# A change to a kernel

A Trainium2 kernel in raw Bass. Each change is traced through the code before it is run; then its result is given, and at the end why.

## The inputs

From the reference program:

~~~python
D_MODEL = 2048
BATCH = 1
SEQ = 256
DEPTH = 1
DEC_BATCH = 8
DEC_SEQ = 1
PAST_LEN = 2048
PAGE_SIZE = 128
N_META = 16
GLA_HEADS = 4
GLA_DK = 128
GLA_DV = 256
GLA_RANK = 16
GLA_TAU = 16.0
GLA_CHUNK = 64
SWA_HEADS = 16
SWA_KV_HEADS = 4
SWA_GROUP = SWA_HEADS // SWA_KV_HEADS
SWA_HD = 64
WINDOW = 128
D_FF = 5632
EPS = 1e-6
GLA_QK = GLA_HEADS * GLA_DK
GLA_V = GLA_HEADS * GLA_DV
SWA_Q = SWA_HEADS * SWA_HD
SWA_KV = SWA_KV_HEADS * SWA_HD
SPLITS = (GLA_QK, GLA_QK, GLA_V, GLA_V, GLA_RANK, SWA_Q, SWA_KV, SWA_KV, D_MODEL, D_MODEL)
IN_PROJ = 2 * GLA_QK + 2 * GLA_V + GLA_RANK + SWA_Q + 2 * SWA_KV + 2 * D_MODEL
kernel_name = "hybrid_gla_swa_macaron_meta_step"
F32 = jnp.float32
_drawn_inputs = setup_inputs
def setup_inputs(seed: int = 0) -> dict:
    key = jax.random.key(seed)
    ks = jax.random.split(key, 32)
    WB = min(WINDOW, PAST_LEN)
    def nrm(k, shape, scale):
        return jax.random.normal(k, shape, F32) * scale
    def gain(k, shape):
        return 1.0 + 0.02 * jax.random.normal(k, shape, F32)
    return {
        "x_prompt": nrm(ks[0], (BATCH, SEQ, D_MODEL), 1.0),
        "x_sample": nrm(ks[1], (DEC_BATCH, DEC_SEQ, D_MODEL), 1.0),
        "cache_meta_k": nrm(ks[2], (DEPTH, DEC_BATCH, N_META, SWA_KV_HEADS, SWA_HD), 1.0),
        "cache_meta_v": nrm(ks[3], (DEPTH, DEC_BATCH, N_META, SWA_KV_HEADS, SWA_HD), 1.0),
        "cache_win_k": nrm(ks[4], (DEPTH, DEC_BATCH, WB, SWA_KV_HEADS, SWA_HD), 1.0),
        "cache_win_v": nrm(ks[5], (DEPTH, DEC_BATCH, WB, SWA_KV_HEADS, SWA_HD), 1.0),
        "state_gla": nrm(ks[6], (DEPTH, DEC_BATCH, GLA_HEADS, GLA_DK, GLA_DV), 1.0),
        "meta_tokens": nrm(ks[7], (N_META, D_MODEL), 1.0),
        "ffn1_norm": gain(ks[8], (DEPTH, D_MODEL)),
        "ffn1_w_in": nrm(ks[9], (DEPTH, D_MODEL, 2 * D_FF), D_MODEL ** -0.5),
        "ffn1_w_out": nrm(ks[10], (DEPTH, D_FF, D_MODEL), D_FF ** -0.5),
        "mix_norm": gain(ks[11], (DEPTH, D_MODEL)),
        "w_in": nrm(ks[12], (DEPTH, D_MODEL, IN_PROJ), D_MODEL ** -0.5),
        "gla_a_up": nrm(ks[13], (DEPTH, GLA_RANK, GLA_QK), GLA_RANK ** -0.5),
        "gla_a_bias": nrm(ks[14], (DEPTH, GLA_QK), 0.1),
        "gla_out_norm": gain(ks[15], (DEPTH, GLA_V)),
        "w_gla_o": nrm(ks[16], (DEPTH, GLA_V, D_MODEL), GLA_V ** -0.5),
        "swa_sinks": nrm(ks[17], (DEPTH, SWA_HEADS), 0.5),
        "w_swa_o": nrm(ks[18], (DEPTH, SWA_Q, D_MODEL), SWA_Q ** -0.5),
        "gate_bias": nrm(ks[19], (DEPTH, 2 * D_MODEL), 0.1),
        "w_out": nrm(ks[20], (DEPTH, D_MODEL, D_MODEL), D_MODEL ** -0.5),
        "ffn2_norm": gain(ks[21], (DEPTH, D_MODEL)),
        "ffn2_w_in": nrm(ks[22], (DEPTH, D_MODEL, 2 * D_FF), D_MODEL ** -0.5),
        "ffn2_w_out": nrm(ks[23], (DEPTH, D_FF, D_MODEL), D_FF ** -0.5),
        "final_norm": gain(ks[24], (D_MODEL,)),
    }
def setup_inputs(seed=0):
    import zlib
    import numpy as np
    out = dict(_drawn_inputs(seed))
    spreads = {}
    factors = {'ffn1_norm': 4.987,
     'gla_out_norm': 59.653,
     'swa_sinks': 64.0,
     'gate_bias': 4.288,
     'ffn2_norm': 21.479,
     'final_norm': 22.479,
     'cache_meta_k': 5.456,
     'cache_meta_v': 4.177,
     'w_swa_o': 3.311}
    for name, (base, spread) in spreads.items():
        noise = np.random.default_rng([zlib.crc32(name.encode()), seed]).standard_normal(out[name].shape)
        drawn = base * np.exp(spread * noise) if base else spread * noise
        out[name] = __import__('jax').numpy.asarray(drawn.astype(out[name].dtype))
    for name, factor in factors.items():
        out[name] = (out[name] * factor).astype(out[name].dtype)
    return out
~~~

## The kernel

This version passes the check below. Parts that the changes do not touch are left out, as marked.

~~~python
from contextlib import ExitStack
import numpy as np
import concourse.bass as bass
from concourse import mybir
ALU = mybir.AluOpType
ACT = mybir.ActivationFunctionType
AX = mybir.AxisListType
F32 = mybir.dt.float32
F32R = mybir.dt.float32r
P = 128
D = 2048
DFF = 5632
KD = D // P
FT = DFF // P
CH = 4
FC = FT // CH
NP_, NS, NM = 256, 8, 16
TR = NP_ + NS
TA = TR + NM
M0 = TR
GH, DK, DV, RANK = 4, 128, 256, 16
# ... lines 22 to 25 left out
NH, HD, WIN = 16, 64, 128
# ... lines 27 to 29 left out
FFN_PAIRS = CH * (FC + KD // 2)
# ... lines 31 to 40 left out
N_PAIRS = FFN2 + FFN_PAIRS
GQ, GK, GV, SQ, SK, SV, KDUP = 0, 4, 8, 16, 24, 26, 28
def build_layer(nc, t):
    ctx = ExitStack()
    with ctx:
        def sb(name, shape, dt=F32):
            return ctx.enter_context(nc.sbuf_tensor(name, shape, dt))
        def sem(name):
            return ctx.enter_context(nc.semaphore(name))
# ... lines 50 to 60 left out
        hT = sb("hT", [P, KD, TA])
        proj = sb("proj", [P, 32, TA])
        rstd = sb("rstd", [P, TA])
# ... lines 64 to 67 left out
        ones = sb("ones", [P, P])
        ident = sb("ident", [P, P])
        gains = sb("gains", [P, 4, KD])
# ... lines 71 to 80 left out
        eps = sb("eps", [P, 1])
        warm = sb("warm", [P, 1])
# ... lines 83 to 93 left out
        acc, sq, std = (at(TA * i, TA) for i in range(5, 8))
        acc2, sq2 = act_a, b_n
# ... lines 96 to 107 left out
        pT_more = [proj[:, 12:14].rearrange("p a t -> p (a t)")[:, 0:512], proj[:, KDUP:KDUP + 2].rearrange("p a t -> p (a t)")[:, 0:512]]
        vm_sparse = proj[:, 9, 0:256].rearrange("p (f j g m) -> p f j g m", f=2, j=4, g=2)
# ... lines 110 to 128 left out
        v_win = proj[:, SK:SK + NS, 0:256]
        v_meta_s = at(512, 256)
        spl, mnz, scan_keep = proj[:, 0:GH, :], proj[:, GH:2 * GH, :], proj[:, 2 * GH, :]
        mask_f = proj[:, 9:12, 0:256]
        a_smp = bc[:, :, NP_:TR]
        km_decay, tab = hT[:, 0:GH, M0:TA], hT[:, GH:2 * GH, M0:TA]
        to_end, before, to_half, half_before, total = tab[:, :, 0:4], tab[:, :, 4:8], tab[:, :, 8:10], tab[:, :, 12:14], tab[:, :, 10:11]
# ... lines 136 to 139 left out
        S_meta, S = at(2112, GH, DV), at(3136, GH, DV)
        oT = proj[:, 8:16, 0:TR]
        SLOT = (1, 0, 2)
        S0 = R[:, 2112:2112 + 3 * GH * DV].rearrange("p (n h v) -> p n h v", n=3, h=GH)
        osq = [proj[:, 0:4, 0:TR], at(5216, 4, TR)]
# ... lines 145 to 150 stand in the diff
        merged, merged_b = proj[:, 0:8, 0:TR], at(0, 8, TR)
        bank = [ctx.enter_context(nc.psum_tensor(f"bank{i}", [P, 512], F32)) for i in range(8)]
        raw_loaded = [sem("raw_loaded0"), sem("raw_loaded1")]
        hi_split, lo_split = sem("hi_split"), sem("lo_split")
        slab_done, bank_free = sem("slab_done"), sem("bank_free")
        gains_loaded = sem("gains_loaded")
        x_loaded = [sem(f"x_loaded{i}") for i in range(4)]
        consts_loaded, tables_loaded = sem("consts_loaded"), sem("tables_loaded")
        eps_set, acc_zero, sq_done, acc_done = sem("eps_set"), sem("acc_zero"), sem("sq_done"), sem("acc_done")
        sq2_done, acc2_done = sem("sq2_done"), sem("acc2_done")
        xhi_done, xlo_done = sem("xhi_done"), sem("xlo_done")
        sumsq_done, std_done, rstd_done = sem("sumsq_done"), sem("std_done"), sem("rstd_done")
        sig_done, acta_done, s_done, shi_done, slo_done = (
            sem(n) for n in ("sig_done", "acta_done", "s_done", "shi_done", "slo_done"))
        gahi_done, galo_done, gad_done, gadT_done = (
            sem(n) for n in ("gahi_done", "galo_done", "gad_done", "gadT_done"))
        kv_out, kdup_done, vtr_done, vtok_done = (sem(n) for n in ("kv_out", "kdup_done", "vtr_done", "vtok_done"))
        scores_done, sc_done, soft_step, exp_done = (
            sem(n) for n in ("scores_done", "sc_done", "soft_step", "exp_done"))
        p_ready, ptr_done, pT_done, so_done, sohi_done, solo_done = (
            sem(n) for n in ("p_ready", "ptr_done", "pT_done", "so_done", "sohi_done", "solo_done"))
        meta_set = sem("meta_set")
        mtr_done, pm_done, sparse_zero, sparse_done, pm_zero = (
            sem(n) for n in ("mtr_done", "pm_done", "sparse_zero", "sparse_done", "pm_zero"))
        kwin_loaded, kmeta_loaded, vwin_loaded, vlast_loaded, vrow_loaded, vmeta_loaded, knew_done, qpad_done = (
            sem(n) for n in ("kwin_loaded", "kmeta_loaded", "vwin_loaded", "vlast_loaded", "vrow_loaded", "vmeta_loaded", "knew_done", "qpad_done"))
        swa_pe, swa_act, swa_dve, wink_out, winv_out = (sem(n) for n in ("swa_pe", "swa_act", "swa_dve", "wink_out", "winv_out"))
        scan_loaded, bias_loaded = sem("scan_loaded"), sem("bias_loaded")
        z_done, prep_act, prep_dve, tab_done, sml_done = (
            sem(n) for n in ("z_done", "prep_act", "prep_dve", "tab_done", "sml_done"))
        aup_zero, mask_step, masks_done = sem("aup_zero"), sem("mask_step"), sem("masks_done")
        own_step, pad_zero = sem("own_step"), sem("pad_zero")
        km_done, kq_diff, kq_exp, kq_mul, lev_pe, att_done = (
            sem(n) for n in ("km_done", "kq_diff", "kq_exp", "kq_mul", "lev_pe", "att_done"))
        meta_tr, meta_tok, smeta_pe, smeta_done, vt_pe, vt_done, kt_pe, kt_done, sfin_pe, sfin_done, o_pe, o_out = (
            sem(n) for n in ("meta_tr", "meta_tok", "smeta_pe", "smeta_done", "vt_pe", "vt_done", "kt_pe", "kt_done",
                             "sfin_pe", "sfin_done", "o_pe", "o_out"))
        state_out, nv_tr, nv_zero, nv_hi, nv_lo = (
            sem(n) for n in ("state_out", "nv_tr", "nv_zero", "nv_hi", "nv_lo"))
        s0_loaded = [sem(f"s0_loaded{i}") for i in range(3)]
        s0_stored = [sem(f"s0_stored{i}") for i in range(3)]
        rhi_done, rlo_done, r_sum = sem("rhi_done"), sem("rlo_done"), sem("r_sum")
        n_pick, n_vbc, n_decay, n_state, n_o, n_oT = (
            sem(n) for n in ("n_pick", "n_vbc", "n_decay", "n_state", "n_o", "n_oT"))
        r_sig, siga_done = sem("r_sig"), sem("siga_done")
        r_done = sem("r_done")
        on_sq, on_add, on_sum, on_std, on_rs, on_w, on_g, ohi_done, olo_done = (
# ... lines 198 to 204 stand in the diff
            return src, (slice(64 * jp, 64 * jp + 64), slice(8 + 2 * g, 10 + 2 * g), slice(blk * WIN, blk * WIN + WIN))
        def decode_out(gp, jp, dst):
            d = dst[64 * jp:64 * jp + 64, 8:16, NP_:TR].rearrange("p (g a j) b -> p a b g j", g=2, a=2)[:, gp]
            s = bank[2][64 * gp:64 * gp + 64, 0:2 * (P + 8)].rearrange("p (g x) -> p g x", g=2)[:, :, 0:P].rearrange(
# ... lines 209 to 212 left out
        def cast(a, like):
            return a.broadcast_to(list(like.shape))
        def half_slab(a):
            return a.rearrange("p (x c) -> p x c", x=2)
        b_tok, k_T, q_T = bc[:, :, 0:NP_], proj[:, GK:GK + GH, 0:NP_], proj[:, GQ:GQ + GH, 0:NP_]
# ... lines 218 to 225 left out
        def diffs(dve, lev):
            out = kq[KQ_OF[lev]]
            if lev <= L64:
# ... lines 229 to 231 left out
                dve.tensor_tensor(o, cast(mid, o), halves_of(b_tok, B, 0), ALU.subtract).then_inc(kq_diff, 1)
                if lev < L64:
                    o = halves_of(out, B, 1)
                    dve.tensor_tensor(o, halves_of(b_tok, B, 1), cast(mid, o), ALU.subtract).then_inc(kq_diff, 1)
            elif lev == L128:
                o, b = (a.rearrange("p h (n c) -> p h n c", n=NB) for a in (out, b_tok))
                dve.tensor_tensor(o[:, :, 0:2], cast(to_half.unsqueeze(3), o[:, :, 0:2]), b[:, :, 0:2],
                                   ALU.subtract).then_inc(kq_diff, 1)
                dve.tensor_tensor(o[:, :, 2:4], b[:, :, 2:4], cast(half_before.unsqueeze(3), o[:, :, 2:4]),
                                   ALU.add).then_inc(kq_diff, 1)
            else:
                o, b = (a.rearrange("p h (n c) -> p h n c", n=NB) for a in (out, b_tok))
                if lev == END:
                    dve.tensor_tensor(o, cast(to_end.unsqueeze(3), o), b, ALU.subtract).then_inc(kq_diff, 1)
                else:
                    dve.tensor_tensor(o, b, cast(before.unsqueeze(3), o), ALU.add).then_inc(kq_diff, 1)
        def decays(act, lev):
            out = kq[KQ_OF[lev]]
            act.wait_ge(kq_diff, DIFFS[lev])
            if lev == L64:
                act.activation(halves_of(out, CP, 0), halves_of(out, CP, 0), ACT.Exp, scale=1.0 / TAU).then_inc(kq_exp, 1)
                act.activation(halves_of(out, CP, 1), halves_of(b_tok, CP, 1), ACT.Exp, scale=1.0 / TAU).then_inc(kq_exp, 1)
            else:
                act.activation(out, out, ACT.Exp, scale=1.0 / TAU).then_inc(kq_exp, 1)
# ... lines 256 to 283 left out
        def place(dve, lev):
            dve.wait_ge(lev_pe, lev + 1)
            for tt in range(2):
                src = bank[BANKS[lev][tt]][:].rearrange("p (h t) -> p h t", h=GH)
                dst = att[tt][:, :, 0:P]
                if lev == D_:
                    dve.tensor_tensor(dst, src, cast(ident[:].unsqueeze(1), dst), ALU.mult).then_inc(att_done, 1)
                else:
                    dve.wait_ge(att_done, ATTS[lev - 1])
                    dve.copy_predicated(dst, cast(masks[:, lev - L1].unsqueeze(1), dst), src).then_inc(att_done, 1)
# ... lines 294 to 297 left out
        def _(sp):
            def load_slab(src, half, b, kt, first=False):
                if not first:
                    sp.wait_ge(lo_split, 2 * half + b - 1)
                sp.dma_start(raw[:, b, 0:kt * P], src).then_inc(raw_loaded[b], 16)
            def load_pairs(w, half0, pairs, kt, i0=0):
                with sp.Fori(i0, pairs) as i:
                    for b in range(2):
                        load_slab(w[bass.ds(i, 1), b], half0 + i, b, kt)
            def load_tokens(q):
                sp.dma_start(hT[:, 4 * q:4 * q + 4, :], t["xT"][:, 4 * q:4 * q + 4, :]).then_inc(x_loaded[q], 16)
            sp.dma_start(gains[:], t["gains"]).then_inc(gains_loaded, 16)
# ... lines 310 to 314 left out
            for dst, name in ((ones, "c_ones"), (ident, "c_ident"), (gbias, "gbias"),
# ... lines 316 to 318 left out
                if name == "a_up":
                    sp.wait_ge(aup_zero, 1)
                sp.dma_start(dst[:] if name != "a_up" else dst, t[name]).then_inc(consts_loaded, 16)
            sp.dma_start(a_up[RANK:2 * RANK], t["a_up"]).then_inc(consts_loaded, 16)
            sp.dma_start(sinks[:], t["sinks"].partition_broadcast(P)).then_inc(consts_loaded, 16)
            sp.dma_start(ga_raw, t["w_ga"]).then_inc(tables_loaded, 16)
            sp.dma_start(scan_keep, t["c_scan"]).then_inc(scan_loaded, 16)
            def ffn(w_in, w_out, half0, first=False):
                for c in range(CH):
                    h = half0 + c * (FC + KD // 2)
# ... lines 329 to 331 left out
            sp.dma_start(dist[:, 0:P], t["c_dist1"][:, 0:P]).then_inc(tables_loaded, 16)
            sp.dma_start(dist[:, P:P + NM], t["c_dist1"][:, 2 * P:]).then_inc(tables_loaded, 16)
            sp.dma_start(dist0, t["c_dist0"]).then_inc(tables_loaded, 16)
# ... lines 335 to 338 left out
            sp.wait_ge(so_done, 4)
            sp.wait_ge(kv_out, 32)
            sp.wait_ge(knew_done, 1)
            sp.dma_start(v_win[VROWS:WIN - 1], t["v_cache"][VROWS:WIN - 1]).then_inc(vlast_loaded, 16)
# ... lines 343 to 345 left out
            load_pairs(t["w_merge"][0:6], GATE_B, 6, KD)
            for n in range(4):
                load_slab(t["w_merge"][12 + n:13 + n, 0], GATE_B2 + n // 2, n % 2, KD)
            load_pairs(t["w_merge"][6:12], MERGE1, 6, KD)
            for n in range(4):
# ... lines 351 to 363 stand in the diff
            sp.wait_ge(state_out, 16)
            for b in range(3):
                sp.wait_ge(s0_stored[b], 16 * len(range(b, NS, 3)))
        @block.gpsimd
        def _(pool):
            pool.memset(eps[:], EPS).then_inc(eps_set, 1)
            pool.memset(a_up, 0.0).then_inc(aup_zero, 1)
            def zero_acc(r):
                if r:
                    pool.wait_ge(sumsq_done, r)
                pool.memset(acc, 0.0).then_inc(acc_zero, 1)
                pool.wait_ge(acc_zero, r + 1)
            def add_square(h, n_sq, T, tiles=1):
                pool.tensor_tensor(sq[:, 0:T], h, h, ALU.mult).then_inc(sq_done, 1)
                pool.wait_ge(sq_done, n_sq)
                pool.tensor_tensor(acc[:, 0:T], acc[:, 0:T], sq[:, 0:T], ALU.add).then_inc(acc_done, tiles)
            zero_acc(0)
            for m in range(0, KD, 2):
                pool.wait_ge(x_loaded[m // 4], 16)
# ... lines 383 to 392 stand in the diff
            def make_mask(i):
                B = 1 << i
                f = mask_f[:, i % 3, 0:P]
                second = f.rearrange("p (n x c) -> p n x c", x=2, c=B)[:, :, 1, :]
                n = P // (2 * B)
# ... lines 398 to 411 left out
            residual_squares(1, SWA_IN - KD // 2, TA)
            pool.wait_ge(prep_dve, 9)
            pool.memset(proj[:, 9, 0:256], 0.0).then_inc(sparse_zero, 1)
            pool.memset(p_meta, 0.0).then_inc(pm_zero, 1)
            pool.wait_ge(bank_free, 2 * GLA_IN)
            pool.dma_start(t["kvT"][:, :, 0:WIN], proj[:, SK:SK + 4, NP_ - WIN:NP_]).then_inc(kv_out, 16)
            pool.dma_start(t["kvT"][:, :, WIN:], proj[:, SK:SK + 4, M0:TA]).then_inc(kv_out, 16)
# ... lines 419 to 460 left out
            for j in range(8):
                if j >= 4:
                    pool.wait_ge(on_g, j - 3)
                pool.tensor_tensor(rsum[:, j % 4], y3_hi[:, j].bitcast(F32), y3_lo[:, j].bitcast(F32),
                                   ALU.add).then_inc(r_sum, 1)
                pool.wait_ge(r_sum, j + 1)
# ... lines 467 to 481 stand in the diff
                act.wait_ge(raw_loaded[b], 16 * (half + 1))
                if not first:
                    act.wait_ge(slab_done, 2 * half + b - 1)
                act.activation(w_hi[:, b, 0:kt * P], raw[:, b, 0:kt * P], ACT.Copy).then_inc(hi_split, 1)
# ... lines 486 to 493 stand in the diff
            def ffn(half0, f0, s_hi, T, r, r_next=None, x_next=None, kt_after=KD):
                for c in range(CH):
                    h0 = half0 + c * (FC + KD // 2)
                    def inner(i, kt_next, last_inner=False, first=False):
                        half, f = h0 + i, f0 + c * FC + i
                        split_hi(half + 1, 0, kt_next)
                        if first:
                            root(r, T)
                        act.wait_ge(bank_free, 2 * half + 1)
# ... lines 503 to 506 left out
                        act.activation(s_hi[:, bass.ds(i, 1), 0:T], s32[:, 0:T], ACT.Copy).then_inc(shi_done, 1)
# ... lines 508 to 511 left out
                    with act.Fori(1 if c == 0 else 0, FC - 1) as i:
                        inner(i, KD)
                    inner(FC - 1, FC, last_inner=True)
                    h1 = h0 + FC
                    last = c == CH - 1
                    def outer(i, kt_next, split=True):
                        for b in range(2):
                            tile_first = isinstance(i, int)
                            if split and not tile_first:
                                split_hi(h1 + i + 1, b, kt_next)
# ... lines 522 to 527 stand in the diff
                        outer(i, FC)
                    outer(KD // 2 - 1, kt_after, split=h1 + KD // 2 < N_PAIRS)
            act.wait_ge(gains_loaded, 16)
            for m in range(KD):
                act.wait_ge(x_loaded[m // 4], 16)
# ... lines 533 to 539 left out
            act.activation(ga_hi, ga_w, ACT.Copy).then_inc(gahi_done, 1)
            act.activation(ga_rest, ga_zero, ACT.Copy).then_inc(gahi_done, 1)
            root(1, TA)
            for n in range(12):
# ... lines 544 to 548 left out
                if n == 3:
                    act.wait_ge(prep_act, 4)
                    act.activation(spl, spl, ACT.Exp, scale=-1.0).then_inc(prep_act, 1)
                    act.wait_ge(prep_act, 5)
                    act.activation(spl, spl, ACT.Ln, bias=1.0).then_inc(prep_act, 1)
                if n == 7:
                    act.wait_ge(prep_dve, 9)
                    act.wait_ge(tab_done, 13)
                    act.activation(km_decay, km_decay, ACT.Exp, scale=1.0 / TAU).then_inc(sml_done, 1)
                    act.activation(a_smp, a_smp, ACT.Exp, scale=1.0 / TAU).then_inc(sml_done, 1)
                    act.activation(total, to_end[:, :, 0:1], ACT.Exp, scale=1.0 / TAU).then_inc(sml_done, 1)
            act.wait_ge(bank_free, 2 * GLA_IN)
            for a in range(2):
                for b in range(2):
                    src, dst = proj[64 * a:64 * a + 64, SK:SK + 2], proj[64 * b:64 * b + 64, KDUP + a:KDUP + 4:2, :]
                    act.activation(dst[:, :, META], src[:, :, M0:TA], ACT.Copy).then_inc(kdup_done, 1)
                    for kc in range(2):
                        act.activation(dst[:, :, CHUNK[kc]], src[:, :, kc * P:kc * P + P], ACT.Copy).then_inc(kdup_done, 1)
            act.wait_ge(sparse_zero, 1)
            for g in range(2):
                src = proj[64 * g:64 * g + 64, SV:SV + 2, M0:TA]
                for f in range(2):
                    dst = vm_sparse[64 * g:64 * g + 64, f, :, g]
                    act.activation(dst, cast(src[:, f:f + 1], dst), ACT.Copy).then_inc(sparse_done, 1)
# ... lines 573 to 579 left out
            def move_meta(u):
                if u % 2:
# ... lines 582 to 586 left out
                    for j in range(4):
                        rows = slice(32 * j, 32 * j + 32)
                        act.activation(p_meta[rows, j], bank[META_BANK[u // 2]][rows, 0:P], ACT.Copy).then_inc(pm_done, 1)
            def move_pT(u):
# ... lines 591 to 593 left out
                for kc in range(u // 2 % 2 + 1):
                    act.activation(pT_of(u, kc), bank[6 + kc][:], ACT.Copy).then_inc(pT_done, 1)
# ... lines 596 to 645 left out
            for e in range(24):
# ... lines 647 to 708 left out
                if e == 13:
# ... lines 710 to 713 left out
                    act.activation(v_split.rearrange("p (a b) -> p a b", a=8),
                                   ones[:].unsqueeze(1).broadcast_to([P, 8, P]), ACT.Copy,
                                   scale=0.0).then_inc(nv_zero, 1)
# ... lines 717 to 737 left out
            for u in range(NS):
# ... lines 739 to 742 left out
                for h in range(GH):
                    act.activation(S0[:, SLOT[u % 3], h], S0[:, SLOT[u % 3], h], ACT.Copy, scale=a_smp[:, h, u:u + 1]).then_inc(n_decay, 1)
                if u:
                    act.wait_ge(n_o, u)
                    act.activation(oT[:, :, NP_ + u - 1], bank[3][:, 0:8], ACT.Copy).then_inc(n_oT, 1)
                split_hi(half + 1, b, KD)
                act.wait_ge(bank_free, 2 * half + b + 1)
                gate_b(8 + u)
            act.wait_ge(n_o, NS)
            act.activation(oT[:, :, NP_ + NS - 1], bank[3][:, 0:8], ACT.Copy).then_inc(n_oT, 1)
# ... lines 753 to 756 left out
            for h in range(GH):
                half, b = GATE_B + 4 + h // 2, h % 2
                split_hi(half + 1, b, KD)
                if h == 0:
                    act.wait_ge(s0_stored[2], 16 * 2)
                    for g in range(GH):
                        act.wait_ge(on_sum, g + 1)
                        act.activation(ostd[:, g], bank[2 + g][:, 0:TR], ACT.Sqrt, bias=eps[:, 0:1],
                                       scale=1.0 / DV).then_inc(on_std, 1)
                if h:
                    for q in range(2 * h - 2, 2 * h):
                        act.wait_ge(on_g, q + 1)
                        act.activation(y3_hi[:, q], ow[:, q % 4], ACT.Copy).then_inc(ohi_done, 1)
                act.wait_ge(bank_free, 2 * half + b + 1)
                gate_b(4 + h)
            for n in range(4):
                half, b = GATE_B2 + n // 2, n % 2
                split_hi(half + 1, b, KD)
                if n == 0:
                    for q in range(2 * GH - 2, 2 * GH):
                        act.wait_ge(on_g, q + 1)
                        act.activation(y3_hi[:, q], ow[:, q % 4], ACT.Copy).then_inc(ohi_done, 1)
                act.wait_ge(bank_free, 2 * half + b + 1)
                act.activation(gate_last[n], gate_last[n], ACT.Sigmoid, bias=gbias[:, 1, n:n + 1]).then_inc(sigb_done, 1)
            with act.Fori(0, 6) as i:
                for b in range(2):
                    split_hi(MERGE1 + i + 1, b, KD)
            def merged_hi(k0, k1, n):
                act.wait_ge(merged_done, n)
                m = merged[:, k0:k1] if k0 < 8 else merged_b[:, k0 - 8:k1 - 8]
                act.activation(x_hi[:, k0:k1, 0:TR], m, ACT.Copy).then_inc(mhi_done, 1)
# ... lines 788 to 796 left out
            with act.Fori(0, KD // 2 - 1) as i:
                for b in range(2):
                    split_hi(W_OUT + i + 1, b, KD)
                    act.wait_ge(bank_free, 2 * (W_OUT + i) + b + 1)
                    tile_hi(2, bass.ds(2 * i + b, 1), y3_hi, TR)
            for b in range(2):
                act.wait_ge(bank_free, 2 * FFN2 - 1 + b)
# ... lines 804 to 810 stand in the diff
                dve.wait_ge(hi_split, 2 * half + b + 1)
                dve.tensor_tensor(w_lo[:, b, 0:kt * P], raw[:, b, 0:kt * P], w_hi[:, b, 0:kt * P].bitcast(F32),
                                  ALU.subtract).then_inc(lo_split, 1)
            def tile_lo(r, m, x, T, n):
                dve.wait_ge(xhi_done, n)
                dve.scalar_tensor_tensor(x[1][:, m, 0:T], hT[:, m, 0:T], gains[:, r, m],
                                         x[0][:, m, 0:T].bitcast(F32), ALU.mult, ALU.subtract).then_inc(xlo_done, 1)
            def inverse(r, T):
                dve.wait_ge(std_done, r + 1)
                dve.reciprocal(rstd[:, 0:T], std[:, 0:T]).then_inc(rstd_done, 1)
                dve.wait_ge(rstd_done, r + 1)
            def ffn(half0, f0, s_hi, s_lo, T, r, r_next=None, x_next=None, kt_after=KD):
                for c in range(CH):
                    h0 = half0 + c * (FC + KD // 2)
                    def inner(i, kt_next, last_inner=False, first=False):
                        half, f = h0 + i, f0 + c * FC + i
                        if first:
                            split_lo(half + 1, 0, kt_next)
                            inverse(r, T)
                        dve.wait_ge(slab_done, 2 * half + 1)
                        dve.tensor_tensor(a_n[:, 0:T], bank[0][:, 0:T], rstd[:, 0:T], ALU.mult).then_inc(bank_free, 1)
# ... lines 832 to 836 left out
                        dve.tensor_tensor(b_n[:, 0:T], bank[1][:, 0:T], rstd[:, 0:T], ALU.mult).then_inc(bank_free, 1)
                        dve.wait_ge(bank_free, 2 * half + 2)
# ... lines 839 to 843 left out
                        dve.tensor_tensor(s_lo[:, bass.ds(i, 1), 0:T], s32[:, 0:T],
                                          s_hi[:, bass.ds(i, 1), 0:T].bitcast(F32), ALU.subtract).then_inc(slo_done, 1)
# ... lines 846 to 849 left out
                    with dve.Fori(1 if c == 0 else 0, FC - 1) as i:
                        inner(i, KD)
                    inner(FC - 1, FC, last_inner=True)
                    h1 = h0 + FC
                    last = c == CH - 1
                    def outer(i, kt_next, split=True):
                        for b in range(2):
                            n, m = 2 * (h1 + i) + b, bass.ds(2 * i + b, 1)
                            dve.wait_ge(slab_done, n + 1)
                            dve.scalar_tensor_tensor(hT[:, m, 0:T], bank[b][:, 0:T], 0.5, hT[:, m, 0:T],
                                                     ALU.mult, ALU.add).then_inc(bank_free, 1)
                            tile_first = isinstance(i, int)
                            if split and not tile_first:
# ... lines 863 to 868 stand in the diff
                        outer(i, FC)
                    outer(KD // 2 - 1, kt_after, split=h1 + KD // 2 < N_PAIRS)
            dve.wait_ge(gains_loaded, 16)
            for m in range(KD):
                tile_lo(0, slice(m, m + 1), (x_hi, x_lo), TA, m + 1)
# ... lines 874 to 876 left out
            dve.tensor_tensor(acc2, hT[:, 1], hT[:, 1], ALU.mult).then_inc(acc2_done, 1)
            for n in range(1, KD // 2):
                dve.tensor_tensor(sq2, hT[:, 2 * n + 1], hT[:, 2 * n + 1], ALU.mult).then_inc(sq2_done, 1)
                dve.wait_ge(sq2_done, n)
                dve.wait_ge(acc2_done, n)
                dve.tensor_tensor(acc2, acc2, sq2, ALU.add).then_inc(acc2_done, 1)
# ... lines 883 to 887 left out
            inverse(1, TA)
            def project(half, b, dst, scale, T, split=True):
                dve.wait_ge(slab_done, 2 * half + b + 1)
                dve.scalar_tensor_tensor(dst, bank[b][:, 0:T], scale, rstd[:, 0:T], ALU.mult, ALU.mult).then_inc(bank_free, 1)
                if split:
                    split_lo(half + 1, b, KD)
            def decay_tables():
# ... lines 895 to 905 left out
                dve.tensor_tensor(km_decay, cast(bc[:, :, TA - 1:TA], km_decay), bc[:, :, M0:TA],
# ... lines 907 to 912 left out
            for i in range(6):
                for b in range(2):
                    T, scale = (TR, HD ** -0.5) if i < 4 else (TA, 1.0)
                    n = 2 * i + b
                    project(SWA_IN + i, b, proj[:, SQ + n, 0:T], scale, T)
                    if n == 0:
                        dve.wait_ge(gad_done, 1)
                        dve.tensor_tensor(gadT, bank[6][:, 0:TA], rstd[:], ALU.mult).then_inc(gadT_done, 1)
# ... lines 921 to 972 left out
            for u in range(8):
                T, scale = (TR, DK ** -0.5) if u < 2 else (TA, 1.0)
# ... lines 975 to 1129 left out
            for h in range(GH):
# ... lines 1131 to 1137 left out
                if h == 1:
                    dve.wait_ge(s0_stored[0], 16 * 3)
                    dve.wait_ge(s0_stored[1], 16 * 3)
                    for g in range(GH):
                        dve.wait_ge(on_std, g + 1)
                        dve.reciprocal(ors[:, g], ostd[:, g]).then_inc(on_rs, 1)
# ... lines 1144 to 1146 left out
                dve.tensor_tensor(merged[:, 4 + h], bank[b][:, 0:TR], rstd[:, 0:TR], ALU.mult).then_inc(bank_free, 1)
# ... lines 1148 to 1152 left out
            for n in range(4):
                half, b = GATE_B2 + n // 2, n % 2
                dve.wait_ge(slab_done, 2 * half + b + 1)
                dve.tensor_tensor(gate_last[n], bank[b][:, 0:TR], rstd[:, 0:TR], ALU.mult).then_inc(bank_free, 1)
# ... lines 1157 to 1161 left out
            def merge(i, tiles, first):
                for b in range(2):
# ... lines 1164 to 1166 left out
                    dve.tensor_tensor(m1, siga[:, bass.ds(n + 4, 1)], bank[b][:, 0:TR], ALU.mult).then_inc(m_step, 1)
                    dve.tensor_tensor(m2, g, bank[2 + b][:, 0:TR], ALU.mult).then_inc(bank_free, 1)
                    dve.wait_ge(m_step, n + 1)
                    dve.wait_ge(bank_free, 2 * half + b + 1)
# ... lines 1171 to 1173 left out
            with dve.Fori(0, 2) as i:
                merge(i, merged, -4)
            with dve.Fori(2, 6) as i:
# ... lines 1177 to 1183 left out
            for n in range(4):
# ... lines 1185 to 1187 left out
                dve.tensor_tensor(m2, gate_last[n], bank[2 + b][:, 0:TR], ALU.mult).then_inc(bank_free, 1)
                dve.wait_ge(m_step, 13 + n)
                dve.wait_ge(bank_free, 2 * half + b + 1)
# ... lines 1191 to 1199 left out
            def residual(i, b, tile_first=False):
                m = bass.ds(2 * i + b, 1)
                dve.wait_ge(slab_done, 2 * (W_OUT + i) + b + 1)
                dve.tensor_tensor(hT[:, m, 0:TR], bank[b][:, 0:TR], hT[:, m, 0:TR], ALU.add).then_inc(bank_free, 1)
                if not tile_first:
                    split_lo(W_OUT + i + 1, b, KD)
                tile_lo(2, m, (y3_hi, y3_lo), TR, 2 * KD + 2 * i + b + 1)
                if tile_first:
                    split_lo(W_OUT + i + 1, b, KD)
            with dve.Fori(0, KD // 2 - 1) as i:
                for b in range(2):
                    residual(i, b)
            for b in range(2):
# ... lines 1213 to 1221 stand in the diff
                pe.wait_ge(hi_split, n + 1)
                if ready is None and beside is None:
                    for half in x:
                        for k in ks:
                            pe.matmul(out, w_hi[:, b, k * P:(k + 1) * P], half[:, k, 0:T],
                                      start=(k == ks[0] and half is x[0]), stop=False)
# ... lines 1228 to 1231 left out
                for k in ks:
                    if ready is not None:
# ... lines 1234 to 1237 left out
                    if beside is not None:
                        beside(k)
                pe.wait_ge(lo_split, n + 1)
                for k in ks:
                    last = pe.matmul(out, w_lo[:, b, k * P:(k + 1) * P], x[0][:, k, 0:T], start=False, stop=(k == ks[-1]))
                    if beside is not None and k != ks[-1]:
                        beside(len(ks) + k)
                return last
            def slab(half, b, kt, x, T, ready=None, first=False, beside=None):
                if not first:
                    pe.wait_ge(bank_free, 2 * half + b - 1)
                product(bank[b][:, 0:T], b, range(kt), x, T, 2 * half + b, ready, beside).then_inc(slab_done, 1)
            def sum_squares(r, T):
                pe.wait_ge(acc_done, KD * (r + 1))
                if r == 0:
                    pe.wait_ge(consts_loaded, 16 * N_CONST)
                    pe.wait_ge(acc2_done, KD // 2)
                    pe.matmul(bank[7][:, 0:T], ones[:], acc2[:, 0:T], start=True, stop=False)
                pe.matmul(bank[7][:, 0:T], ones[:], acc[:, 0:T], start=(r > 0), stop=True).then_inc(sumsq_done, 1)
# ... lines 1257 to 1260 left out
            def ffn(half0, f0, x, s, T, r):
                for c in range(CH):
                    h0 = half0 + c * (FC + KD // 2)
                    i0 = 0
                    if c == 0:
                        slab(h0, 0, KD, x, T, ready=tiles_of_norm(r), first=half0 == 0)
# ... lines 1267 to 1275 left out
                    h1 = h0 + FC
                    slab(h1, 0, FC, s, T, ready=lambda k: pe.wait_ge(slo_done, f0 + c * FC + k + 1))
# ... lines 1278 to 1476 left out
            def decode_outputs(u, n):
# ... lines 1478 to 1484 left out
                last = pe.matmul(bank[3][:, n:n + 1], S0[:, SLOT[u % 3], h, q * P:(q + 1) * P],
                                 proj[:, GQ + h, NP_ + u:NP_ + u + 1], start=True, stop=True)
# ... lines 1487 to 1500 left out
            for h in range(GH):
                slab(GATE_B + 4 + h // 2, h % 2, KD, x, TR)
                if h == 0:
                    pe.wait_ge(n_oT, NS)
                    for g in range(GH):
                        pe.wait_ge(on_add, g // 2 + 1)
                        pe.matmul(bank[2 + g][:, 0:TR], ones[:], osq[g // 2][:, g % 2 * 2], start=True, stop=True).then_inc(on_sum, 1)
            def branches(half, b, ready=None):
                n = 2 * half + b
                pe.wait_ge(bank_free, n - 1)
# ... lines 1511 to 1518 left out
            with pe.Fori(1, 6) as i:
# ... lines 1520 to 1523 left out
            pe.wait_ge(bank_free, 2 * W_OUT - 1)
            product(bank[0][:, 0:TR], 0, (*range(4, KD), *range(4)), x, TR, 2 * W_OUT,
                    ready=lambda k: pe.wait_ge(mlo_done, 5 if k == 3 else k // 4 or 4)).then_inc(slab_done, 1)
            slab(W_OUT, 1, KD, x, TR)
            with pe.Fori(1, KD // 2) as i:
# ... lines 1529 to 1535 stand in the diff
def _cols(np_, v):
    return np_.ascontiguousarray(v.reshape(-1, 128).T)
def kernel(**inputs):
    import numpy as _np
# ... lines 1540 to 1560 left out
    both = _slabs(_np, cat([x["w_gla_o"][0], x["w_swa_o"][0]], 0), KD)
# ... lines 1562 to 1565 left out
    a["gains"] = con(_np.stack([_cols(_np, v) for v in norms], 1))
# ... lines 1567 to 1615 left out
~~~

## The check

Each version is built for the chip and then run in the instruction-level simulator with its race detector on. The run must end, and the outputs must be finite and agree with the reference within bounds. A version can fail by a data race, a semaphore race, a deadlock, NaN or inf, wrong values, a read of memory that it has not written, or a refusal by the build. The simulator fills memory that was never written with NaN and refuses most reads of bytes that still belong to an earlier tile. The race detector takes semaphore waits and drains, with what follows from them, as order. Queue order serves between TensorE's matmuls and transposes, except in the row-tile case below; on another engine it does not order a compute instruction's write after an earlier compute instruction's read, whatever the distance. It also counts as data races, when nothing orders them, two engines on one PSUM bank and 32-partition quadrant, reads included; two matmuls from different row tiles of one tiling mode into one bank and quadrant; and two Pool instructions in which different Q7 cores both read or both write the same 16 partitions, the cores being counted from each operand's start partition. A wait on an engine's compute instruction covers its earlier compute instructions. Most reads of SBUF or PSUM bytes last written under another tensor's name are refused, padding included.

## Change 1, to the kernel above

~~~diff
--- before.py
+++ after.py
@@ -145,6 +145,9 @@
         ostd, ors = at(4160, GH, TR), at(2112, GH, TR)
         ow, rsum = at(5216, 4, TR), proj[:, 0:4, 0:TR]
         m1, m2 = at(5184, TR), at(5184 + TR, TR)
+        h_gain, last_square = proj[:, 0:KD, 0:TR], acc2[:, 0:TR]
+        Y_DVE = [(0, 2), (2, 6), (6, 11)]
+        Y_POOL = [(11, 14), (14, 16)]
         gate_last = [at(3168, TR), at(3168 + TR, TR), at(3168 + 2 * TR, TR), at(6272, TR)]
         r_act, r_sg = proj[:, 0:2, 0:TR // 2], proj[:, 2:4, 0:TR // 2]
         siga = proj[:, 16:32, 0:TR]
@@ -198,7 +201,8 @@
             sem(n) for n in ("on_sq", "on_add", "on_sum", "on_std", "on_rs", "on_w", "on_g", "ohi_done", "olo_done"))
         sigb_done, m_step, merged_done, mhi_done, mlo_done = (
             sem(n) for n in ("sigb_done", "m_step", "merged_done", "mhi_done", "mlo_done"))
-        y_done, y_gain, y_last, y_out = (sem(n) for n in ("y_done", "y_gain", "y_last", "y_out"))
+        y_done, y_gain, y_pool, y_out = (sem(n) for n in ("y_done", "y_gain", "y_pool", "y_out"))
+        last_sq_done, rstd_copied = sem("last_sq_done"), sem("rstd_copied")
         def branch_rows(p, gi, jp):
             g, blk = unit(2 * p + gi)
             src = bank[6][64 * gi:64 * gi + 64, :].rearrange("p (j e q) -> p e j q", j=2, e=2)[:, jp]
@@ -351,13 +355,10 @@
                 load_slab(t["w_merge"][12 + n:13 + n, 1], MERGE2 + n // 2, n % 2, KD)
             load_pairs(t["w_o"], W_OUT, KD // 2, KD)
             ffn(t["w2_in"], t["w2_out"], FFN2)
-            for q in range(4):
-                if q < 3:
-                    sp.wait_ge(y_done, 4 * q + 4)
-                else:
-                    sp.wait_ge(y_last, 4)
-                sp.dma_start(t["yT"][:, 4 * q:4 * q + 4, :], hT[:, 4 * q:4 * q + 4, 0:TR]).then_inc(y_out, 16)
-            sp.wait_ge(y_out, 64)
+            for q, (m0, m1_) in enumerate(Y_DVE):
+                sp.wait_ge(y_done, q + 1)
+                sp.dma_start(t["yT"][:, m0:m1_, :], h_gain[:, m0:m1_]).then_inc(y_out, 16)
+            sp.wait_ge(y_out, 16 * (len(Y_DVE) + len(Y_POOL)))
             sp.wait_ge(kv_out, 32)
             sp.wait_ge(wink_out, 16)
             sp.wait_ge(winv_out, 16)
@@ -383,10 +384,10 @@
                 if m:
                     pool.wait_ge(acc_done, m)
                 add_square(hT[:, m, :], m // 2 + 1, TA, tiles=2)
-            def residual_squares(r, half0, T):
+            def residual_squares(r, half0, T, tiles=KD):
                 pool.wait_ge(bank_free, 2 * half0)
                 zero_acc(r)
-                with pool.Fori(0, KD) as m:
+                with pool.Fori(0, tiles) as m:
                     pool.wait_ge(bank_free, 2 * half0 + m + 1)
                     pool.wait_ge(acc_done, KD * r + m)
                     add_square(hT[:, bass.ds(m, 1), 0:T], KD * r - KD // 2 + m + 1, T)
@@ -467,15 +468,11 @@
                 pool.wait_ge(on_w, j + 1)
                 pool.tensor_tensor(ow[:, j % 4], ow[:, j % 4], rsum[:, j % 4], ALU.mult).then_inc(on_g, 1)
             residual_squares(2, W_OUT, TR)
-            residual_squares(3, N_PAIRS - KD // 2, TR)
-            for m in range(KD - 4, KD):
-                h = hT[:, m, 0:TR]
-                pool.tensor_tensor(h, h, gains[:, 3, m:m + 1].broadcast_to([P, TR]), ALU.mult).then_inc(y_gain, 1)
+            residual_squares(3, N_PAIRS - KD // 2, TR, tiles=KD - 1)
             pool.wait_ge(rstd_done, 4)
-            for m in range(KD - 4, KD):
-                h = hT[:, m, 0:TR]
-                pool.wait_ge(y_gain, m - KD + 5)
-                pool.tensor_tensor(h, h, rstd[:, 0:TR], ALU.mult).then_inc(y_last, 1)
+            for m in range(Y_POOL[0][0], KD):
+                pool.wait_ge(y_gain, m + 1)
+                pool.tensor_tensor(h_gain[:, m], h_gain[:, m], rstd[:, 0:TR], ALU.mult).then_inc(y_pool, 1)
         @block.scalar
         def _(act):
             def split_hi(half, b, kt, first=False):
@@ -486,8 +483,11 @@
             def tile_hi(r, m, x, T):
                 act.activation(x[:, m, 0:T], hT[:, m, 0:T], ACT.Copy,
                                scale=gains[:, r, m]).then_inc(xhi_done, 1)
-            def root(r, T):
-                act.activation(warm[:], eps[:, 0:1], ACT.Sqrt)
+            def tile_gain(m):
+                act.activation(h_gain[:, m], hT[:, m, 0:TR], ACT.Copy, scale=gains[:, 3, m]).then_inc(y_gain, 1)
+            def root(r, T, warmed=False):
+                if not warmed:
+                    act.activation(warm[:], eps[:, 0:1], ACT.Sqrt)
                 act.wait_ge(sumsq_done, r + 1)
                 act.activation(std[:, 0:T], bank[7][:, 0:T], ACT.Sqrt, bias=eps[:, 0:1],
                                scale=1.0 / D).then_inc(std_done, 1)
@@ -522,6 +522,11 @@
                             if last and x_next is not None:
                                 act.wait_ge(bank_free, 2 * (h1 + i) + b + 1)
                                 tile_hi(r_next, bass.ds(2 * i + b, 1), x_next, T)
+                            if last and x_next is None:
+                                if tile_first and b == 1:
+                                    act.activation(warm[:], eps[:, 0:1], ACT.Sqrt)
+                                act.wait_ge(bank_free, 2 * (h1 + i) + b + 1)
+                                tile_gain(bass.ds(2 * i + b, 1))
                             if split and tile_first:
                                 split_hi(h1 + i + 1, b, kt_next)
                     with act.Fori(0, KD // 2 - 1) as i:
@@ -804,7 +809,12 @@
                 tile_hi(2, slice(KD - 2 + b, KD - 1 + b), y3_hi, TR)
                 split_hi(FFN2, b, KD)
             ffn(FFN2, FT, x_hi, TR, 2)
-            root(3, TR)
+            root(3, TR, warmed=True)
+            act.wait_ge(rstd_done, 4)
+            act.activation(bank[6][:, 0:TR], rstd[:, 0:TR], ACT.Copy).then_inc(rstd_copied, 1)
+            for m0, m1_ in Y_POOL:
+                act.wait_ge(y_pool, m1_ - Y_POOL[0][0])
+                act.dma_start(t["yT"][:, m0:m1_, :], h_gain[:, m0:m1_]).then_inc(y_out, 16)
         @block.vector
         def _(dve):
             def split_lo(half, b, kt):
@@ -863,6 +873,10 @@
                                 split_lo(h1 + i + 1, b, kt_next)
                             if last and x_next is not None:
                                 tile_lo(r_next, m, x_next, T, KD * r_next + 2 * i + b + 1)
+                            if last and x_next is None and tile_first and b == 1:
+                                dve.wait_ge(bank_free, 2 * N_PAIRS)
+                                dve.tensor_tensor(last_square, hT[:, KD - 1, 0:TR], hT[:, KD - 1, 0:TR],
+                                                  ALU.mult).then_inc(last_sq_done, 1)
                             if split and tile_first:
                                 split_lo(h1 + i + 1, b, kt_next)
                     with dve.Fori(0, KD // 2 - 1) as i:
@@ -1213,9 +1227,13 @@
                 residual(KD // 2 - 1, b, tile_first=True)
             ffn(FFN2, FT, x_hi, x_lo, TR, 2)
             inverse(3, TR)
-            for m in range(KD - 4):
-                dve.scalar_tensor_tensor(hT[:, m, 0:TR], hT[:, m, 0:TR], gains[:, 3, m:m + 1], rstd[:, 0:TR],
-                                         ALU.mult, ALU.mult).then_inc(y_done, 1)
+            for m0, m1_ in Y_DVE:
+                y = h_gain[:, m0:m1_]
+                dve.wait_ge(y_gain, m1_)
+                if m0:
+                    dve.wait_ge(rstd_copied, 1)
+                r = bank[6][:, 0:TR] if m0 else rstd[:, 0:TR]
+                dve.tensor_tensor(y, y, cast(r.unsqueeze(1), y), ALU.mult).then_inc(y_done, 1)
         @block.tensor
         def _(pe):
             def product(out, b, ks, x, T, n, ready=None, beside=None):
@@ -1529,7 +1547,10 @@
                 for b in range(2):
                     slab(W_OUT + i, b, KD, x, TR)
             ffn(FFN2, FT, y, x, TR, 2)
-            sum_squares(3, TR)
+            pe.wait_ge(acc_done, KD * 4 - 1)
+            pe.matmul(bank[7][:, 0:TR], ones[:], acc[:, 0:TR], start=True, stop=False)
+            pe.wait_ge(last_sq_done, 1)
+            pe.matmul(bank[7][:, 0:TR], ones[:], last_square, start=False, stop=True).then_inc(sumsq_done, 1)
 def _slabs(np_, w, kt):
     K, N = w.shape
     return np_.ascontiguousarray(w.reshape(kt, 128, N // 128, 128).transpose(2, 1, 0, 3)).reshape(N // 128, 128, kt * 128)
~~~

### Trace

1. The hunks in order.
 - Names: `h_gain` is `proj[:, 0:16, 0:264]` and `last_square` is `acc2[:, 0:264]` (acc2 is `act_a`). `Y_DVE` covers tiles 0-10, `Y_POOL` tiles 11-15.
 - Semaphores: `y_last` becomes `y_pool`; `last_sq_done` and `rstd_copied` are added.
 - SP: three stores from `h_gain`, then a wait for `y_out` 80.
 - Pool: `residual_squares` gains `tiles`, and the last call uses 15. Pool then scales tiles 11-15 by `rstd`.
 - ACT: `tile_gain`, `warmed`, the gain step in the last FFN chunk, a copy of `rstd` to `bank[6]`, two stores.
 - DVE: the square of tile 15, then three grouped multiplies.
 - PE: two matmuls into `bank[7]` in place of `sum_squares(3, TR)`.

2. Does the new branch also fire in the first FFN? It needs `last and x_next is None`. If it fired there, DVE's `wait_ge(bank_free, 2 * N_PAIRS)` would hang. The first FFN's call is left out. However, norm 2 starts its counts at `2 * KD + 2 * i + b + 1`, so 32 earlier `xhi_done` increments exist. The opening loop gives 16, and the other 16 match `tile_lo(r_next, ..., KD * r_next + 2 * i + b + 1)` with r_next=1. The printed `ffn(FFN2, FT, x_hi, TR, 2)` passes no `x_next`, so the branch that makes those 16 belongs to the first FFN. The new branch is FFN2's only.

3. ACT in the last chunk, h1 = N_PAIRS-8. At i=0, b=0 it does `split_hi(h1+1, 0)`, which needs `slab_done` 2*h1+1, then waits `bank_free` 2*h1+1. DVE gives that after the same slab, before its own `split_lo`. A middle trip, i=3 b=1, waits 2*h1+8. The peeled trip i=7 has `split` false and waits 2*N_PAIRS-1, then 2*N_PAIRS. DVE's last increment makes exactly 2*N_PAIRS. No cycle: DVE needs only PE's slab and ACT's split, both earlier in their queues.

4. Operands of `tile_gain(bass.ds(2 * i + b, 1))`: input and output are [128, 1, 264] and the scale is `gains[:, 3, m]`, the same form as `tile_hi`. `gains` has four rows. Copy with a per-partition scale is an ordinary activation. The extra Sqrt on `warm` follows the one in `root(2)`. That one is ordered by `std_done`, DVE's reciprocal and the later `bank_free` waits.

5. Are bytes of `proj` tiles 0-15 still in use when ACT writes them? FFN2's outer slabs read the s pair, `x_hi` and `x_lo`. These cannot lie in `proj`, since `project` writes `proj` tiles while PE streams that pair. The weight buffers are live through the same phase. `merged` (tiles 0-7) is read into `x_hi`/`x_lo` before W_OUT: ACT's reads signal `mhi_done`, and PE's W_OUT slab waits `mlo_done`. The reads of `oT` and `rsum` end before the `on_g` values that ACT waits for. All precede slabs whose evacuation is counted by `bank_free`, so the wait at 2*h1+1 covers them on DVE, PE, ACT and, through those chains, Pool. The address of `y3_hi` is left out. Even so, inner slabs are its readers in FFN2, and `bank_free` at 2*h1+1 follows them all. The printed kvT stores read tiles 24-27 only.

6. Is `hT` overwritten under the gain step? The last write of tile m is the DVE residual counted by `bank_free`; afterwards ACT, Pool and DVE only read. The old in-place gain on `hT` is gone with its waits, so there is no write after those reads.

7. `last_square` shares `act_a`. DVE's last inner write and reads of `act_a` feed s, whose `slo_done` PE awaits before the outer slabs; DVE then waits `slab_done`. The DVE write at the end is ordered after both. DVE also waits for its own `bank_free` 2*N_PAIRS, which makes tile 15 complete before it is read, where the DVE queue alone would not. Does `act_a` overlap `acc`? Norm 0 fills `acc` on Pool and `acc2` on DVE at once, both live, so they are disjoint.

8. Pool: `acc_done` is 48 after norm 2. `zero_acc(3)` waits `sumsq_done` 3. Trip m=0 waits `acc_done` 48 and makes 49; m=7 makes 56; m=14 waits 62 and makes 63. `sq_done` waits are 48-8+m+1, that is 41 to 55, and match one increment per trip. PE waits `KD * 4 - 1` = 63. Tiles 0-14 are in `acc` and tile 15 in `last_square`, so the sum is whole.

9. PE: the first matmul has start=True, stop=False; the second accumulates over the same columns with stop=True and raises `sumsq_done` to 4. The Trainium skill's PSUM page says a matmul without first_mm adds where the bit is set, which the first has just done, and nothing else writes `bank[7]` between. ACT's earlier read of `bank[7]` in `root(2)` precedes `std_done` 3, hence DVE's evacuations, hence Pool's 63. No bank conflict there.

10. ACT `root(3)` waits `sumsq_done` 4 and makes `std_done` 4; DVE's `inverse(3)` makes `rstd_done` 4. The old `std` read by DVE is complete, because `last_sq_done` from a later DVE instruction gates PE and so ACT. ACT then waits `rstd_done` 4 and copies to `bank[6]`, a 4-byte write, legal by the PSUM page.

11. Could another engine be on `bank[6]`? FFN slabs use `bank[0]` and `bank[1]`, the sums use `bank[7]`, and the printed `bank[6]` users belong to the mixer. Those precede FFN2 through many `bank_free` waits. DVE's groups at m0=2 and 6 wait `rstd_copied` 1 before reading the bank, and ACT does not touch it again. Each DVE multiply has one PSUM input and one SBUF input. The broadcast `r.unsqueeze(1)` to [128, n, 264] repeats over the middle dim, and partitions stay in dim 0.

12. Final scaling. DVE waits `y_gain` 2, 6, 11, satisfied in ACT order before ACT reaches `root(3)`. Pool waits `y_gain` 12 to 16 and `rstd_done` 4. DVE tiles 0-10 and Pool tiles 11-15 are disjoint, and together they cover all 16. All Pool operands start at partition 0, so each Q7 core keeps its own partitions.

13. Stores. SP waits `y_done` 1, 2, 3, one increment per DVE group. ACT waits `y_pool` 3 and 5; Pool makes five. Five stores of 16 give 80, and `wait_ge(y_out, 16 * (3 + 2))` waits for the total, so no partial count is misread although two queues add to it. ACT is an HWDGE issuer, and plain SBUF to DRAM is legal there.

14. Scoping: `m1_` does not hide `m1`, which `merge` uses. `y` and `r` become locals of the vector function; the printed vector lines use no outer `y` or `r` before that. Left-out lines could, but none is shown.

15. Every count closes, and values equal h*gain*rstd as before up to rounding. The riskiest new access is ACT writing `h_gain` into `proj` while PE still streams slabs. It is closed by `act.wait_ge(bank_free, 2 * (h1 + i) + b + 1)` together with the s pair lying outside `proj`. The second is the `bank[6]` read, closed by `dve.wait_ge(rstd_copied, 1)`. The forecast is that the version passes; the remaining doubt is in left-out address lines.

Verdict before the run: it passes the check (chance of passing: 87 in 100).

### Result

The version passed the check. It also gave the right result on a Trainium2 chip.

## Why change 1 passed

A near version failed with a data race:

~~~text
PsumBankConflict: PSUM bank conflict (core 0): DVE READ(bank6) and the earlier Activation READ(bank6) both use PSUM bank 6, partitions 0-31, and nothing orders them: the earlier instruction is Activation instruction #950 and engine DVE is only synchronized with Activation instructions through #949.
Prior Instruction I-2633 : ACT Activation wait:S[rstd_done]>=4 out=[dt.float32@rstd_set:[[280, 128], [1, 264]]] in=[dt.float32@bank6_set:[[512, 128], [1, 264]], 0, 1, 0] func=ActivationFunctionType.Copy  update:S[rstd_copied]++1
[cut]
~~~

From that version to this one:

~~~diff
--- before.py
+++ after.py
@@ -147,5 +147,5 @@
         m1, m2 = at(5184, TR), at(5184 + TR, TR)
         h_gain, last_square = proj[:, 0:KD, 0:TR], acc2[:, 0:TR]
-        Y_DVE = [(0, 4), (4, 8), (8, 11)]
+        Y_DVE = [(0, 2), (2, 6), (6, 11)]
         Y_POOL = [(11, 14), (14, 16)]
         gate_last = [at(3168, TR), at(3168 + TR, TR), at(3168 + 2 * TR, TR), at(6272, TR)]
@@ -470,5 +470,5 @@
             residual_squares(2, W_OUT, TR)
             residual_squares(3, N_PAIRS - KD // 2, TR, tiles=KD - 1)
-            pool.wait_ge(rstd_copied, 1)
+            pool.wait_ge(rstd_done, 4)
             for m in range(Y_POOL[0][0], KD):
                 pool.wait_ge(y_gain, m + 1)
@@ -812,5 +812,5 @@
             root(3, TR, warmed=True)
             act.wait_ge(rstd_done, 4)
-            act.activation(rstd[:, 0:TR], bank[6][:, 0:TR], ACT.Copy).then_inc(rstd_copied, 1)
+            act.activation(bank[6][:, 0:TR], rstd[:, 0:TR], ACT.Copy).then_inc(rstd_copied, 1)
             for m0, m1_ in Y_POOL:
                 act.wait_ge(y_pool, m1_ - Y_POOL[0][0])
@@ -1227,11 +1227,12 @@
                 residual(KD // 2 - 1, b, tile_first=True)
             ffn(FFN2, FT, x_hi, x_lo, TR, 2)
-            dve.wait_ge(std_done, 4)
-            dve.reciprocal(bank[6][:, 0:TR], std[:, 0:TR]).then_inc(rstd_done, 1)
-            dve.wait_ge(rstd_done, 4)
+            inverse(3, TR)
             for m0, m1_ in Y_DVE:
                 y = h_gain[:, m0:m1_]
                 dve.wait_ge(y_gain, m1_)
-                dve.tensor_tensor(y, y, cast(bank[6][:, 0:TR].unsqueeze(1), y), ALU.mult).then_inc(y_done, 1)
+                if m0:
+                    dve.wait_ge(rstd_copied, 1)
+                r = bank[6][:, 0:TR] if m0 else rstd[:, 0:TR]
+                dve.tensor_tensor(y, y, cast(r.unsqueeze(1), y), ALU.mult).then_inc(y_done, 1)
         @block.tensor
         def _(pe):
~~~

The easiest place to break is `bank[6]`, which two engines use within the last few instructions. ACT runs `act.activation(bank[6][:, 0:TR], rstd[:, 0:TR], ACT.Copy).then_inc(rstd_copied, 1)`, and DVE multiplies from that bank. The line that keeps it right is `dve.wait_ge(rstd_copied, 1)` under `if m0`. The first group, m0=0, takes `rstd[:, 0:TR]` from SBUF, so it needs no wait for the copy and touches no PSUM. In this tail ACT uses the bank only in that one copy, so DVE's two later groups have it alone.

The near version put the reciprocal in `bank[6]`. ACT, released by `rstd_done` 4, copied the bank to `rstd`, while DVE, after waiting only for `rstd_done` and `y_gain`, multiplied from the same bank. The message names that copy, I-2633, and a DVE read of bank 6, with DVE synchronized only through #949 and the copy being #950. The DVE read is cut off; it is likely the first multiply.

The rule is in the message, in the check and on the Trainium skill's PSUM page, which counts reads against reads on one bank and quadrant as a collision. No data hazard is needed. The near version's run on a chip: not run.

The trace in hindsight. Step 11 decided the `bank[6]` question, closing it with `rstd_copied`. One sentence there is false: "Each DVE multiply has one PSUM input and one SBUF input". That holds for the two groups at m0=2 and m0=6; the first group reads `h_gain` and `rstd`, both SBUF, and that choice lets it run without the wait.

Step 5 argues from other uses that the s pair lies outside `proj`; the defining lines are left out. Step 7 likewise rests on left-out uses of `act_a`, and step 14 on unseen uses of `y` and `r`. The simulator pass shows no fault from these in its run, and the chip gave the right result. The counts 63, 41 to 55, 80 and 12 to 16 recount correctly.

To carry over. When a value is passed through a PSUM bank late in a kernel, check every pair of accesses by two engines to that bank and quadrant, reads against reads included, for a semaphore wait between them.
